# A change to a kernel

A Trainium2 kernel in raw Bass. Each change is traced through the code before it is run; then its result is given, and at the end why.

## The inputs

From the reference program:

~~~python
D_MODEL = 1024
BATCH = 1
SEQ = 512
DEPTH = 2
EPS = 1e-6
HEAD_DIM = 64
BRANCH_W = 512
N_BRANCH = 4
HG_HEADS = 8
HG_DK = 64
HG_DV = 64
HG_CHUNK = 64
MLA_HEADS = 8
MLA_Q_RANK = 256
MLA_KV_RANK = 128
MLA_NOPE = 64
MLA_ROPE = 32
MLA_V = 64
ROPE_BASE = 10000.0
MAX_POS_OFFSET = 4096
DIFF_HEADS = 4
DIFF_QK = 64
DIFF_V = 128
SWA_Q_HEADS = 8
SWA_KV_HEADS = 2
SWA_WINDOW = 128
Q_BLOCK = 128
N_EXPERTS = 16
N_GROUPS = 4
TOP_K = 2
D_FF_EXPERT = 256
IN_SPLITS = (
    HG_HEADS * HG_DK, HG_HEADS * HG_DK, HG_HEADS * HG_DV, HG_HEADS * HG_DV,
    MLA_Q_RANK, MLA_KV_RANK, MLA_ROPE,
    DIFF_HEADS * 2 * DIFF_QK, DIFF_HEADS * 2 * DIFF_QK, DIFF_HEADS * DIFF_V,
    SWA_Q_HEADS * HEAD_DIM, SWA_KV_HEADS * HEAD_DIM, SWA_KV_HEADS * HEAD_DIM,
    N_BRANCH * D_MODEL,
)
N_IN = sum(IN_SPLITS)
SPLIT_POINTS = tuple(sum(IN_SPLITS[:i + 1]) for i in range(len(IN_SPLITS) - 1))
kernel_name = 'hybrid_gated_hgrn2_mla_diff_swa_moe'
~~~

The reference program's inputs, by name, type and shape:

~~~text
x: float32 [1, 512, 1024]
c: float32 [1, 1024]
positions: int32 [1, 512]
ada_w: float32 [2, 1024, 6144]
ada_b: float32 [2, 6144]
norm_mix: float32 [2, 1024]
norm_ffn: float32 [2, 1024]
w_in: float32 [2, 1024, 8864]
hg_lb_logits: float32 [2, 512]
hg_onorm: float32 [2, 64]
mla_q_norm: float32 [2, 256]
mla_kv_norm: float32 [2, 128]
mla_w_uq: float32 [2, 256, 768]
mla_w_ukv: float32 [2, 128, 1024]
mla_qk_norm: float32 [2, 2, 96]
diff_qk_norm: float32 [2, 2, 64]
diff_lam: float32 [2, 4, 64]
diff_onorm: float32 [2, 128]
swa_qk_norm: float32 [2, 2, 64]
swa_sinks: float32 [2, 8]
w_branch: float32 [2, 4, 512, 1024]
w_out: float32 [2, 1024, 1024]
router_w: float32 [1024, 16]
router_bias: float32 [16]
moe_w_gate: float32 [2, 16, 1024, 256]
moe_w_up: float32 [2, 16, 1024, 256]
moe_w_down: float32 [2, 16, 256, 1024]
~~~

## The kernel

This version passes the check below. Parts that the changes do not touch are left out, as marked.

~~~python
import math
from contextlib import ExitStack, contextmanager
import numpy as np
import concourse.bass as bass
from concourse import mybir
from concourse.alu_op_type import AluOpType as ALU
F32, F32R, I32 = mybir.dt.float32, mybir.dt.float32r, mybir.dt.int32
ACT = mybir.ActivationFunctionType
AX = mybir.AxisListType.X
P = 128
D, S, DEPTH = 1024, 512, 2
NT, NC = S // P, D // P
EPS = 1e-6
HEADS, HD = 8, 64
QR, KVR, NOPE, ROPE = 256, 128, 64, 32
# ... lines 16 to 18 left out
BW, NB = 512, 4
NE, NG, FF = 16, 4, 256
PER = NE // NG
SLOT = 2048
RING = 4
GATES = 32
# ... lines 25 to 43 left out
ROW_AT = {}
# ... lines 45 to 49 left out
class Program:
    def __init__(self, eng, name, rate):
        self.eng, self.name, self.rate = eng, name, rate
        self.count, self.frames = {}, []
    def value(self, kind, sem, less=0):
        key = kind, sem.name
        v, fixed = None, self.count.get(key, 0) + (sem.name.rstrip("0123456789") in PRIMED) - less
        path = ()
        for loop, i, before in self.frames:
# ... lines 59 to 67 left out
    def mark(self, sem, n=1):
        key = "seen", sem.name
        self.count[key] = self.count.get(key, 0) + n
    def next(self, sem, n=1):
        self.mark(sem, n)
        return self.value("seen", sem)
    def so_far(self, sem):
        return self.value("seen", sem)
    def gives(self, sem, n=1):
        key = "sent", sem.name
        self.count[key] = self.count.get(key, 0) + n
        return n
    def given(self, sem, less=0):
        return self.value("sent", sem, less)
    @contextmanager
    def loop(self, name, n):
# ... lines 84 to 89 left out
        for key, c in done.items():
            self.rate[self.name, path, key] = c
            self.count[key] = self.count.get(key, 0) + c * n
class Sweep:
# ... lines 94 to 97 left out
    def head(self, n):
        h = n % self.per_tile
        return (h % 2) * 4 + h // 2 if self.kind == "swa" else h
# ... lines 101 to 104 left out
    def banks(self, n):
        return (6, 7) if self.kind == "diff" else (6 + n % 2,)
    def blocks(self, n):
        t = self.tile(n)
# ... lines 109 to 121 stand in the diff
    return [("ada", 4 * s + u + i) for i in range(2)]
RING_ORDER = ([("ada", n) for n in range(8)] + [(c, u) for c in ("hf", "hq", "hi", "hg") for u in range(2)]
# ... lines 124 to 132 stand in the diff
    n, j = divmod(l * len(RING_ORDER) + RING_ORDER.index(key), RING)
    return j, n
def split_place(l, key):
# ... lines 136 to 139 left out
AFTER = {("c", 0): ("c", 2), ("hg_y", 0): ("c", 3), ("up", 0): ("c", 4), ("turn", 0): ("c", 5), ("turn", 2): ("gate", 5),
         ("d", 0): ("d", 2), ("d", 1): ("gate", 7), ("d", 2): ("gate", 8)}
AFTER_UNIT = {"mla": {6: ("gate", 6), 18: ("d", 0)},
              "diff": {4: ("gate", 9), 7: ("gate", 10), 10: ("gate", 11), 13: ("gate", 12)},
              "swa": {1: ("gate", 13), 9: ("gate", 14), 17: ("gate", 15)}}
AFTER_SWEEP = {"mla": ("d", 1)}
LOW_AFTER = dict(AFTER)
LOW_AFTER["up", 1], LOW_AFTER["up", 3] = LOW_AFTER.pop(("turn", 0)), LOW_AFTER.pop(("turn", 2))
# ... lines 148 to 156 left out
def strewn(lag):
    units = NT * (LEVELS + 1)
    at = {}
    for i, key in enumerate([("gate", 1), ("gate", 2), ("gate", 3), ("gate", 4), ("c", 0), ("c", 1)]):
# ... lines 161 to 164 left out
def build(nc, a, out, rate):
    with ExitStack() as ctx:
# ... lines 167 to 172 left out
        ring = sb("ring", RING, SLOT)
        WH = sb("WH", 2, SLOT)
        X = sb("X", NC, S)
# ... lines 176 to 178 left out
        TM = sb("TM", NT, 1024)
        CM = sb("CM", NT, 416)
        DQK = sb("DQK", NT, 1024)
# ... lines 182 to 215 left out
        done = sb("done", 4)
# ... lines 217 to 240 left out
        spare = sb("spare", D)
        ps = ctx.enter_context(nc.psum_tensor("ps", [P, 8, 512], F32))
        def signal(name):
            return ctx.enter_context(nc.semaphore(name))
        def signals(name, n=2):
            return [signal(f"{name}{i}") for i in range(n)]
        filled, emptied, handed = (signals(n, 8) for n in ("filled", "emptied", "handed"))
        slot_loaded, slot_used = (signals(n, RING) for n in ("slot_loaded", "slot_used"))
# ... lines 249 to 252 left out
        expert_loaded, over_loaded = signals("expert_loaded", SLOTS), signals("over_loaded", AHEAD)
        (rows_gathered, rows_used, turned, turn_copied, gate_up_done, hidden_ready, down_done,
         y_ready, y_stored, mixed, mixed_turned) = (signals(n) for n in (
# ... lines 256 to 277 stand in the diff
             "h_copied", "h_stored", "routed", "expert_used", "silu_ready", "hidden_turned",
             "hidden_copied", "first_scaled", "mixed_used", "scaled", "summed", "act_high", "act_ready"))
        waited = signal("waited")
        h_dram = nc.dram_tensor("h_rows", (S, D), F32).ap()
        gate_dram = nc.dram_tensor("gate_logits", (GATES // 4, P, 4, S), F32).ap()
        x_dram = nc.dram_tensor("x_cols", (P, NC * S), F32).ap()
        y_dram = nc.dram_tensor("y_rows", (2 * S, D), F32).ap()
        block = ctx.enter_context(nc.Block())
        def row(name, lo=0, n=None):
            at, w = ROW_AT[name]
            return rows[:, at + lo:at + lo + (w if n is None else n)]
# ... lines 289 to 294 left out
        def heads(ap, n):
            return ap.rearrange("p (h d) -> p h d", h=n)
        def flat(ap):
            return ap.rearrange("p a b -> p (a b)")
# ... lines 299 to 322 left out
        swa_sq = flat(TM8[:, 5:7])[:, 0:640]
        sc = flat(SC[:, :, :])
        rt, rg = heads(sc[:, 3 * S:3 * S + 6 * NT * NE], 6), heads(sc[:, 3 * S + 6 * NT * NE:3 * S + 6 * NT * (NE + NG)], 6)
        ang, angk = SC[:, 1, 0:NT * HALF].rearrange("p (t h) -> p t h", t=NT), SC[:, 2, 0:2 * NT * HALF].rearrange(
            "p (a t h) -> p a t h", a=2, t=NT)
        y_tok = {"mla": Y[:, 3], "diff": flat(DQK[:, 0:2]).rearrange("p (t s) -> p t s", t=NT),
                 "swa": flat(DQK[:, 2:4]).rearrange("p (t s) -> p t s", t=NT)}
        probs = [[SC[:, 2 * i + j] for j in range(2)] for i in range(2)]
        probsT = [heads(SC[:, 4 + i], NT) for i in range(2)]
# ... lines 332 to 335 left out
        low = [rounded("ring", j * SLOT, SLOT) for j in range(RING)]
        Hc, Mc = ([x[:, k] for k in range(NC)] for x in (H, M3))
        M_r = chunks(rounded("M16", 0, NC * S))
        gates_out = {"hgrn": [sqkv[:, i * S:(i + 1) * S] for i in range(2)]}
# ... lines 340 to 345 stand in the diff
        w_ukv = [flat(Y[:, 1])[:, 1536:2048], SC[:, 5]]
        experts = ([flat(Y[:, b]) for b in range(NB)] + [ring[:, j] for j in range(RING)]
                   + [flat(x[:, 2 * i:2 * i + 2]) for x in (TM, DQK) for i in range(2)])
        h_tok = [sqkv[:, t * D:(t + 1) * D] for t in range(3)] + [flat(DVt[:, :, :])[:, 0:D]]
        rows_in = [M16[:, i * D:(i + 1) * D] for i in range(2)]
        rows_T = [heads(M16[:, (2 + i) * D:(3 + i) * D], NC) for i in range(2)]
        onehot = heads(sc[:, 0:2 * S], 2 * NT)
        where = [heads(sc[:, 2 * S + i * 2 * NT * BLOCKS:2 * S + (i + 1) * 2 * NT * BLOCKS], 2 * NT)
                 for i in range(2)]
        place_of, whole = heads(sc[:, 5 * S:5 * S + 2 * NT * NE], 2), heads(sc[:, 5 * S + 128:5 * S + 320], 3)
# ... lines 356 to 359 left out
        hidden_T = heads(sc[:, 4 * S:4 * S + FF], 2)
        y_rows = flat(CM[:, :, :])[:, 0:D], spare[:, 0:D]
        y_two = [heads(flat(Y[:, t]), 2) for t in range(NT)]
        acc = spare[:, 0:D], sc[:, 4 * S:]
# ... lines 364 to 367 left out
        def norm_of(step, t):
            if step == "hg_norm":
                return hgO[:, t], SC[:, 0], HEADS, HD
            if step == "c_norm":
                w, at = ((QR, 0), (KVR, QR))[t]
# ... lines 373 to 381 left out
        def _(eng):
            p = Program(eng, "sp", rate)
            def alone():
                eng.sem_inc(waited, 1)
            xd = a["x"].rearrange("b (t p) d -> p (b t) d", p=P)
            for t in range(NT):
                eng.dma_start(xin[:, t], xd[:, t]).then_inc(inputs_loaded, p.gives(inputs_loaded, 16))
            eng.dma_start(rw[:, :, :], a["router_w"].rearrange("(k p) e -> p k e", p=P)).then_inc(
                inputs_loaded, p.gives(inputs_loaded, 16))
            due = {}
            def gate_store(n):
                kind = max((k for k in FIRST_GATE if FIRST_GATE[k] <= n), key=FIRST_GATE.get)
                eng.wait_ge(gates_copied, p.next(gates_copied))
                alone()
                eng.dma_start(gate_dram[n // 4, :, n % 4], gates_out[kind][n % 2]).then_inc(
                    gates_stored[n % 2], p.gives(gates_stored[n % 2], 16))
            def load(key, parts):
                j, n = ring_place(l, key)
                for c in due.pop(n * RING + j - RING, ()):
                    gate_store(c)
                eng.wait_ge(slot_used[j], n + 1)
                alone()
                for dst, src in parts(j):
                    eng.dma_start(dst, src).then_inc(slot_loaded[j], p.gives(slot_loaded[j], 16))
            def layer(name, i):
                ap = a[name][bass.ds(i, 1)]
                return ap.rearrange("a b c -> (a b) c") if len(ap.shape) == 3 else ap
            def cols(w, c0, n):
                def parts(j):
                    src = w.rearrange("(k p) n -> p k n", p=P)
                    dst = ring[:, j, 0:NC * n].rearrange("p (k n) -> p k n", k=NC)
                    for h in range(4):
                        yield dst[:, 2 * h:2 * h + 2], src[:, 2 * h:2 * h + 2, bass.ds(c0, n)]
                return parts
            for l in range(DEPTH):
                eng.wait_ge(params_used, p.so_far(params_used))
                p.mark(params_used)
                for name, w in ROWS:
                    src = a[name][bass.ds(l, 1)]
                    if len(src.shape) == 3:
                        src = src.rearrange("a b c -> a (b c)")
                    eng.dma_start(row(name), src.partition_broadcast(P).rearrange("p a w -> p (a w)")).then_inc(
                        params_loaded, p.gives(params_loaded, 16))
                for lo, name, n in ((0, "ada_b", 48), (48, "norm_mix", NC), (56, "norm_ffn", NC)):
                    eng.dma_start(pcols[lo:lo + n, :],
                                         a[name][bass.ds(l, 1)].rearrange("a (k p) -> (a k) p", p=P)).then_inc(
                        params_loaded, p.gives(params_loaded, 16))
                w_in = layer("w_in", l)
                def branch(q):
                    def parts(j):
                        src = a["w_branch"][bass.ds(l, 1), q % NB].rearrange("a (k p) n -> p (a k) n", p=P)
# ... lines 433 to 438 stand in the diff
                    if key == ("c", 2):
                        eng.wait_ge(stage_done, p.next(stage_done))
# ... lines 441 to 471 stand in the diff
                        if kind == "gate":
                            j, n = ring_place(l, key)
                            due[n * RING + j] = (2 * i, 2 * i + 1)
                        load(key, cols(w_in, COL[FIRST[kind]] + i * 256, KVR + ROPE if kind == "ckv" else 256))
                p.mark(gates_used, 2)
                def expert(b, m):
                    s = (3 * b + m) % SLOTS
                    name = ("moe_w_gate", "moe_w_up", "moe_w_down")[m]
                    w = a[name].rearrange("l e (p k) n -> l e p (k n)", p=P)[bass.ds(l, 1), b]
                    eng.dma_start(experts[s], w.rearrange("a p x -> (a p) x")).then_inc(
                        expert_loaded[s], p.gives(expert_loaded[s], 16))
                eng.wait_ge(stage_done, p.next(stage_done))
                alone()
                for n in (*range(NB), *range(NB + RING, SLOTS)):
                    expert(n // 3, n % 3)
                for n in range(NB, NB + RING):
                    j = n - NB
                    eng.wait_ge(slot_used[j], len(range(j, (l + 1) * len(RING_ORDER), RING)) + 1)
                    alone()
# ... lines 491 to 510 left out
        def _(eng):
            p = Program(eng, "pe", rate)
            for sem in (*slot_used, *sq_used, *qk_used, *attn_used, *tile_used, *split_used):
                eng.sem_inc(sem, 1)
            def alone():
                eng.sem_inc(waited, 1)
            owed = []
            def later(sem):
                owed.append(sem)
# ... lines 520 to 522 left out
            def mm(o, lhsT, rhs, start=True, stop=True, last=False, transpose=False):
# ... lines 524 to 527 left out
                if owed and not last:
                    ins.then_inc(owed[0], p.gives(owed.pop(0)))
                return ins
            def turn(o, src, k=P, last=False):
# ... lines 532 to 535 left out
            def slot(key):
                j, n = ring_place(l, key)
                eng.wait_ge(slot_loaded[j], 64 * (n + 1))
# ... lines 539 to 557 left out
            def tokens(key, n=256, banks=(0, 2, 1, 3), order=range(NT)):
# ... lines 559 to 566 left out
                for sem in used:
                    later(sem)
            def features(key, banks, ready=None):
# ... lines 570 to 572 left out
                for n in range(2 * NC):
                    m, k = divmod(n, NC) if ready is None else (n % 2, n // 2)
                    if ready is not None and m == 0:
                        eng.wait_ge(h_ready, ready[k])
# ... lines 577 to 581 left out
                for sem in used:
                    later(sem)
            def gates(kind, n, units):
# ... lines 585 to 590 left out
                for at in range(lo, hi):
# ... lines 592 to 599 left out
                    if k == NC - 1:
                        ins.then_inc(gates_done, p.gives(gates_done))
                        if c % 2:
                            for sem in used:
                                later(sem)
            eng.wait_ge(constants_ready, p.next(constants_ready))
            eng.wait_ge(inputs_loaded, p.next(inputs_loaded, 80))
# ... lines 607 to 640 left out
            held = {}
# ... lines 642 to 683 left out
            def chunk_outputs(pr):
# ... lines 685 to 689 left out
                for c in range(NT):
# ... lines 691 to 693 left out
                    for h in range(2):
                        last = c == 3 and h == 1
                        ins = mm(o[:, h * HD:(h + 1) * HD], attnT[pr % 2][h][:, c], TM[:, c, pr * P + h * HD:pr * P + (h + 1) * HD], c == 0, c == 0 or h == 1, last=last)
                        if last:
                            ins.then_inc(filled[b], p.gives(filled[b]))
                            p.mark(emptied[b])
# ... lines 700 to 706 stand in the diff
                        last = k == 1
                        ins = mm(bank(f, 384), cT[:, k, tt(t)], w_uq[:, k, f * 384:(f + 1) * 384], k == 0, k == 1, last=last)
                        if last:
# ... lines 710 to 716 left out
            def mla_turn(t):
                qk = heads(qk_tile[t % 2], 2 * HEADS)
# ... lines 719 to 786 left out
            def section(b, s=0):
                free(b)
                eng.wait_ge(summed, p.next(summed))
# ... lines 790 to 795 left out
            def do(step, i):
# ... lines 797 to 828 left out
                elif step == "swa_turn":
                    eng.wait_ge(gained, p.next(gained, 4))
                    for t in range(NT):
# ... lines 832 to 839 left out
                        turn(ps[:, 3, 0:P], SQKV[:, t, 512:640], last=True).then_inc(
# ... lines 841 to 851 left out
            for l in range(DEPTH):
                free(0)
                eng.wait_ge(params_loaded, p.next(params_loaded, 48 + 16 * len(ROWS)))
                alone()
                turn(ps[:, 0, 0:NCOLP], pcols[0:NCOLP, :], k=NCOLP, last=True).then_inc(
# ... lines 857 to 860 left out
                for s in range(2):
                    section(1, s)
                ready = [p.next(h_ready) for _ in range(NC)]
# ... lines 864 to 876 left out
                    chunk_outputs(pr)
                later(stage_done)
                eng.wait_ge(gates_copied, p.next(gates_copied))
# ... lines 880 to 885 stand in the diff
                for g in range(2):
                    for br in range(NB):
                        wb, used = slot(("branch", g * NB + br))
                        wb = heads(wb, 4)
                        for j in range(4):
                            m = MERGE_BANKS[((g * NB + br) * 4 + j) % 3]
# ... lines 892 to 896 left out
                        later(used)
                        if g * NB + br in (3, 6):
                            section(4)
                ready = fresh()
                later(stage_done)
                for u in range(4):
                    *w, used = weights(("out", u))
# ... lines 904 to 910 left out
                    for sem in used:
                        later(sem)
# ... lines 913 to 915 left out
                for k in range(NC):
                    eng.wait_ge(h_ready, p.next(h_ready))
# ... lines 918 to 1063 left out
        def _(eng):
            p = Program(eng, "act", rate)
            def split_high(key, parts=None):
                j, n = ring_place(l, key)
                i, m = split_place(l, key)
                size, at = split_size(key), 0
                if parts is None or parts == 0:
                    eng.wait_ge(slot_loaded[j], 64 * (n + 1))
                    eng.wait_ge(split_used[i], m + 1)
                if parts is not None:
                    size, at = SLOT // 4, SLOT // 4 * parts
                act(high[i][:, at:at + size], ring[:, j, at:at + size], ACT.Copy).then_inc(
                    high_ready[i], p.gives(high_ready[i], 4 if parts is None else 1))
            def acts_high(src, dst, after=None):
                for x, y in zip(src, dst):
                    if after is not None:
                        eng.wait_ge(after, p.next(after))
                    act(y, x, ACT.Copy).then_inc(act_high, p.gives(act_high))
            for b in (2, 3, 6, 7):
                eng.sem_inc(emptied[b], 1)
                eng.sem_inc(handed[b], 1)
# ... lines 1085 to 1101 stand in the diff
            eng.wait_ge(scalar_step, p.given(scalar_step))
            act(lbw[:, 1], lbw[:, 1], ACT.Ln, bias=consts[:, 1:2]).then_inc(tables_ready, p.gives(tables_ready))
            eng.wait_ge(setup_ready, p.next(setup_ready))
# ... lines 1105 to 1117 left out
            def feature_norm(ready=False):
                for c in range(NC):
# ... lines 1120 to 1126 left out
                    act(SC[:, i], X[:, c], ACT.Square).then_inc(sq_ready[i], p.gives(sq_ready[i]))
                eng.wait_ge(filled[2], p.next(filled[2]))
                act(SC[:, 2], bank(2), ACT.Ln, scale=1.0 / D, bias=consts[:, 0:1]).then_inc(
# ... lines 1130 to 1132 left out
            def shift(at, to, sem):
                for c in range(NC):
                    eng.wait_ge(scaled, p.next(scaled))
                    act(to[c], H[:, c], ACT.Identity, bias=mod[:, at + c:at + c + 1]).then_inc(sem, p.gives(sem))
# ... lines 1137 to 1181 left out
            def do(step_, i):
# ... lines 1183 to 1208 left out
                elif step_ == "up":
# ... lines 1210 to 1212 left out
                    for f in range(2):
# ... lines 1214 to 1218 left out
                        act(heads(mlaV[:, i, f * 256:(f + 1) * 256], 4), kv[:, :, NOPE:], ACT.Copy).then_inc(
# ... lines 1220 to 1245 left out
            for l in range(DEPTH):
                exp_and_ln()
                eng.wait_ge(x_ready, p.so_far(x_ready))
                eng.dma_start(x_dram, flat(X[:, :, :])).then_inc(x_spilled, p.gives(x_spilled, 16))
                feature_norm()
                eng.wait_ge(lamsum_ready, p.next(lamsum_ready))
                act(lams[:, 2:4], lams[:, 0:2], ACT.Exp).then_inc(lamexp_ready, p.gives(lamexp_ready))
# ... lines 1253 to 1259 stand in the diff
                eng.wait_ge(decay_step, p.next(decay_step))
                act(L, fb, ACT.Abs).then_inc(scalar_step, p.gives(scalar_step))
                eng.wait_ge(scalar_step, p.given(scalar_step))
                act(L, L, ACT.Exp, scale=-1.0).then_inc(scalar_step, p.gives(scalar_step))
                eng.wait_ge(scalar_step, p.given(scalar_step))
                act(L, L, ACT.Ln, bias=consts[:, 1:2]).then_inc(log_ready, p.gives(log_ready))
                eng.wait_ge(decay_step, p.next(decay_step))
                act(kf, kf, ACT.Exp).then_inc(k_ready, p.gives(k_ready))
                split_high(("hi", 0))
                eng.wait_ge(decay_step, p.next(decay_step))
# ... lines 1270 to 1273 left out
                act(L, L, ACT.Ln, bias=consts[:, 1:2]).then_inc(log_ready, p.gives(log_ready))
# ... lines 1275 to 1282 left out
                for u in range(2):
                    for t in range(NT):
                        b = 2 + t % 2
                        eng.wait_ge(filled[b], p.next(filled[b]))
                        act(TM[:, t, 512 + u * 256:512 + (u + 1) * 256], bank(b, 256), ACT.Silu).then_inc(
# ... lines 1288 to 1334 left out
                for g in range(2):
                    for br in range(NB):
                        q = g * NB + br
                        eng.wait_ge(gates_loaded[q % 2], p.next(gates_loaded[q % 2], 16))
                        act(gates_in[q % 2], gates_in[q % 2], ACT.Sigmoid).then_inc(gates_ready, p.gives(gates_ready))
# ... lines 1340 to 1357 left out
                eng.wait_ge(h_ready, p.given(h_ready))
# ... lines 1359 to 1400 left out
            for t in range(NT):
                eng.wait_ge(handed[1], p.next(handed[1]))
                eng.dma_start(out.rearrange("b (t p) d -> p (b t) d", p=P)[:, t], xin[:, t]).then_inc(
                    out_stored, p.gives(out_stored, 16))
            eng.wait_ge(out_stored, p.given(out_stored))
        @block.vector
        def _(eng):
            p = Program(eng, "dve", rate)
            def acts_low(src, dst, hi):
# ... lines 1410 to 1439 stand in the diff
                    emptied[b], p.gives(emptied[b]))
            for b in (0, 1, 4, 5):
                eng.sem_inc(emptied[b], 1)
                eng.sem_inc(handed[b], 1)
            for sem in (params_used, x_ready):
                eng.sem_inc(sem, 1)
# ... lines 1446 to 1452 stand in the diff
            eng.wait_ge(vector_step, p.given(vector_step))
            v.scalar_tensor_tensor(out=lbw[:, 1], in0=lbw[:, 0], scalar=-1.0, in1=lbw[:, 0],
                                          op0=ALU.mult, op1=ALU.max).then_inc(
# ... lines 1456 to 1503 left out
            for c in range(NC):
                eng.wait_ge(filled[c % 2], p.next(filled[c % 2]))
                v.tensor_copy(X[:, c], bank(c % 2)).then_inc(
                    (handed if c == NC - 1 else emptied)[c % 2], p.gives((handed if c == NC - 1 else emptied)[c % 2]))
            def feature_norm(scale_at, norm_at, low=False):
# ... lines 1509 to 1512 left out
                for c in range(NC):
                    v.scalar_tensor_tensor(out=H[:, c], in0=X[:, c], scalar=gain[:, c:c + 1], in1=SC[:, 2],
                                           op0=ALU.mult, op1=ALU.mult).then_inc(scaled, p.gives(scaled))
                    if low and c:
                        h_low(c - 1)
# ... lines 1518 to 1524 stand in the diff
                x = x if len(x.shape) == 3 else heads(x, n)
                eng.wait_ge(squares_ready, p.next(squares_ready))
                tmp = tmp if len(tmp.shape) == 3 else heads(tmp, n)
# ... lines 1528 to 1536 left out
            def rowmax(s, n):
                t, h, w = s.tile(n), s.head(n), len(s.blocks(n)) * P
                bs = s.banks(n)
                for i, b in enumerate(bs):
                    eng.wait_ge(filled[b], p.next(filled[b]))
                    if s.kind == "swa":
# ... lines 1543 to 1574 left out
            def tile_out(s, t):
# ... lines 1576 to 1590 left out
                v.tensor_tensor(heads(dst, HEADS), bank3(b, HEADS, HD), spread(lrec[:, :], HD), ALU.mult).then_inc(
# ... lines 1592 to 1633 left out
            for l in range(DEPTH):
# ... lines 1635 to 1637 left out
                eng.wait_ge(params_loaded, p.next(params_loaded, 48 + 16 * len(ROWS)))
# ... lines 1639 to 1662 left out
                eng.wait_ge(lamexp_ready, p.next(lamexp_ready))
# ... lines 1664 to 1681 left out
                v.tensor_scalar(flat(hgK), flat(fb), -1.0, 0.0, ALU.mult, ALU.min).then_inc(
                    decay_step, p.gives(decay_step))
                eng.wait_ge(log_ready, p.next(log_ready))
# ... lines 1685 to 1692 left out
                v.tensor_tensor(flat(fb), flat(fb), flat(hgO), ALU.subtract).then_inc(
# ... lines 1694 to 1698 left out
                v.memset(flat(DQK[:, 0:2]), 0.0).then_inc(vector_step, p.gives(vector_step))
                v.memset(DQK[:, 3], 0.0).then_inc(vector_step, p.gives(vector_step))
                eng.wait_ge(log_ready, p.next(log_ready))
# ... lines 1702 to 1790 left out
                held = None
                for g in range(2):
                    for br in range(NB):
                        q = g * NB + br
                        eng.wait_ge(gates_ready, p.next(gates_ready))
                        for j in range(4):
# ... lines 1797 to 1799 left out
                            gate = gates_in[q % 2][:, j * S:(j + 1) * S]
# ... lines 1801 to 1803 left out
                            else:
                                eng.wait_ge(added[j % 2], p.so_far(added[j % 2]))
                                p.mark(added[j % 2])
# ... lines 1807 to 1816 stand in the diff
                        v.memset(done[:, 2:3], 0.0).then_inc(gates_used, p.gives(gates_used))
                        if q == 0:
                            v.memset(done[:, 3:4], 0.0).then_inc(params_used, p.gives(params_used))
                        if q in (3, 6):
                            section(4, (3 + q // 3) * NC)
# ... lines 1822 to 1824 left out
                eng.wait_ge(x_back, p.next(x_back, 16))
                for c in range(NC):
                    i = c % 2
                    eng.wait_ge(filled[i], p.next(filled[i]))
                    v.scalar_tensor_tensor(out=X[:, c], in0=bank(i), scalar=mod[:, 2 * NC + c:2 * NC + c + 1],
                                                     in1=X[:, c], op0=ALU.mult, op1=ALU.add).then_inc(
# ... lines 1831 to 1997 left out
        def _(eng):
            p = Program(eng, "pool", rate)
            def split_low(key, parts=None):
                j = ring_place(l, key)[0]
                i, m = split_place(l, key)
                size, at = split_size(key), 0
                if parts is not None:
                    size, at = SLOT // 4, SLOT // 4 * parts
                eng.wait_ge(high_ready[i], 4 * m + (4 if parts is None else parts + 1))
# ... lines 2007 to 2012 left out
            def alone():
                eng.sem_inc(waited, 1)
# ... lines 2015 to 2032 left out
            for lv in range(LEVELS):
                h = 1 << lv
                n = P // (2 * h)
                up = lmask[:, lv].rearrange("p (n a h) -> p n a h", n=n, a=2)[:, :, 1]
                eng.memset(up, 1.0).then_inc(pool_step, p.gives(pool_step))
# ... lines 2038 to 2092 left out
            def do(step_, i):
                if step_ == "hg_norm":
                    for t in range(NT):
                        o = hgO[:, t]
                        gains([(heads(o, HEADS), repeat(row("hg_onorm"), HEADS))],
                              lambda: eng.tensor_tensor(o, o, TM[:, t, 512:1024], ALU.mult).then_inc(
# ... lines 2099 to 2126 left out
            for l in range(DEPTH):
                p.mark(handed[2])
                eng.wait_ge(rows_ready, p.next(rows_ready))
# ... lines 2130 to 2232 left out
    for _ in range(2):
# ... lines 2234 to 2237 left out
~~~

## The check

Each version is built for the chip and then run in the instruction-level simulator with its race detector on. The run must end, and the outputs must be finite and agree with the reference within bounds. A version can fail by a data race, a semaphore race, a deadlock, NaN or inf, wrong values, a read of memory that it has not written, or a refusal by the build. The simulator fills memory that was never written with NaN and refuses most reads of bytes that still belong to an earlier tile.

## Change 1, to the kernel above

~~~diff
--- before.py
+++ after.py
@@ -109,13 +109,13 @@
         return list(range(max(t - 1, 0) if self.kind == "swa" else 0, t + 1))
 MLA, DIFF, SWA = Sweep("mla", HEADS), Sweep("diff", DH), Sweep("swa", HEADS)
 SCHEDULE = [("hg_norm", 0), ("c", 0), ("ada", 0), ("c", 1), ("hg_y", 0), ("c_norm", 0), ("ada", 1), ("c", 2),
-            ("section", 2), ("c_turn", 0), ("up", 0), ("c", 3), ("up", 1), ("turn", 0), ("c", 4),
-            ("up", 2), ("turn", 1), ("up", 3), ("turn", 2), ("ada", 2), ("c", 5), ("turn", 3),
+            ("c_turn", 0), ("up", 0), ("c", 3), ("up", 1), ("turn", 0), ("c", 4),
+            ("up", 2), ("turn", 1), ("up", 3), ("turn", 2), ("section", 2), ("ada", 2), ("c", 5), ("turn", 3),
             ("sweep", MLA), ("dif_norm", 0), ("d", 0), ("dif_norm", 1), ("ada", 3), ("d", 1), ("dif_norm", 2),
             ("d", 2), ("dif_norm", 3), ("mla_y", 0), ("swa_norm", 0), ("swa_norm", 1),
             ("swa_norm", 2), ("section", 3), ("swa_norm", 3), ("dif_turn", 0), ("swa_turn", 0),
             ("sweep", DIFF), ("dif_post", 0), ("sweep", SWA), ("dif_y", 0), ("swa_y", 0)]
-ADA_IN_MERGE = {0: 0, 1: 2, 3: 0, 4: 2}
+ADA_IN_MERGE = {0: 0, 1: 1, 3: 2, 4: 3}
 def gate_keys(kind):
     return [("gate", FIRST_GATE[kind] // 2 + i) for i in range(GATE_SLOTS[kind])]
 def ada_keys(s, u):
@@ -124,9 +124,8 @@
               + [("cq", 0), ("ckv", 0)] + gate_keys("hgrn")
               + [("c", 0), ("c", 1)] + ada_keys(2, 0) + [("c", 2), ("c", 3)] + ada_keys(2, 2)
               + [("c", 4), ("c", 5)] + ada_keys(3, 0) + gate_keys("mla")
-              + [("d", 0)] + ada_keys(3, 2) + [("d", 1), ("d", 2)] + gate_keys("diff") + gate_keys("swa")
-              + [key for q in range(2 * NB) for key in
-                 [("branch", q)] + (ada_keys(4 + q // 3, ADA_IN_MERGE[q]) if q in ADA_IN_MERGE else [])]
+              + [("d", 0), ("d", 1)] + ada_keys(3, 2) + [("d", 2)] + gate_keys("diff") + gate_keys("swa")
+              + [("branch", q) for q in range(2 * NB)]
               + [("out", u) for u in range(4)])
 SPLITS = [key for key in RING_ORDER if key[0] not in ("ada", "branch")]
 def ring_place(l, key):
@@ -256,22 +255,22 @@
              "rows_gathered", "rows_used", "turned", "turn_copied", "gate_up_done", "hidden_ready",
              "down_done", "y_ready", "y_stored", "mixed", "mixed_turned"))
         y_loaded = signals("y_loaded", NT)
-        (inputs_loaded, setup_loaded, params_loaded, out_stored) = (signal(n) for n in (
-            "inputs_loaded", "setup_loaded", "params_loaded", "out_stored"))
+        (inputs_loaded, seteven_loaded, params_loaded, out_stored) = (signal(n) for n in (
+            "inputs_loaded", "seteven_loaded", "params_loaded", "out_stored"))
         gates_stored, gates_loaded = signals("gates_stored"), signals("gates_loaded")
         vector_step, scalar_step, pool_step = (
             signal(n) for n in ("vector_step", "scalar_step", "pool_step"))
         (constants_ready, setup_ready, tables_ready, gates_done, gates_copied, gates_ready,
-         gates_used, stage_done, x_spilled, x_back, up_loaded,
-         params_used, rows_ready, lamsum_ready, lamexp_ready, h_high, h_ready, decay_step, log_ready,
+         gates_used, stage_done, x_spilled, x_back, even_loaded, odd_loaded,
+         params_used, rows_ready, lamsum_ready, lamexp_ready, h_ready, decay_step, log_ready,
          k_ready, b_ready, qin_ready, edec_ready, squares_ready,
          sums_ready, rms_ready, normed, gained, rowmax_ready, probs_ready, x_ready,
          h_copied, h_stored,
          routed, expert_used, silu_ready, hidden_turned, hidden_copied, first_scaled, mixed_used,
          scaled, summed, act_high, act_ready) = (signal(n) for n in (
              "constants_ready", "setup_ready", "tables_ready", "gates_done", "gates_copied",
-             "gates_ready", "gates_used", "stage_done", "x_spilled", "x_back", "up_loaded",
-             "params_used", "rows_ready", "lamsum_ready", "lamexp_ready", "h_high", "h_ready",
+             "gates_ready", "gates_used", "stage_done", "x_spilled", "x_back", "even_loaded", "odd_loaded",
+             "params_used", "rows_ready", "lamsum_ready", "lamexp_ready", "h_ready",
              "decay_step", "log_ready", "k_ready",
              "b_ready", "qin_ready", "edec_ready", "squares_ready", "sums_ready", "rms_ready",
              "normed", "gained", "rowmax_ready", "probs_ready", "x_ready",
@@ -340,6 +339,7 @@
         gates_out["mla"] = gates_out["diff"] = gates_out["swa"] = [
             flat(CM[:, :, :])[:, i * S:(i + 1) * S] for i in range(2)]
         gates_in = [flat(DVt[:, :, :]), sqkv[:, 0:4 * S]]
+        late_ada = [flat(x[:, 2 * i:2 * i + 2]) for x in (TM, DQK) for i in range(2)]
         act_hi = chunks(rounded("H", 0, NC * S))
         H_hi, H_lo = chunks(rounded("X", 0, NC * S)), act_hi
         w_uq = flat(Y[:, 1])[:, 0:1536].rearrange("p (k n) -> p k n", k=2)
@@ -433,6 +433,15 @@
                         for h in range(4):
                             yield ring[:, j, h * 512:(h + 1) * 512], src[:, h, bass.ds(q // NB * 512, 512)]
                     return parts
+                def gate_load(q):
+                    eng.dma_start(gates_in[q % 2], gate_dram[2 * (q % NB) + q // NB].rearrange("p c s -> p (c s)")).then_inc(
+                        gates_loaded[q % 2], p.gives(gates_loaded[q % 2], 16))
+                def late(i):
+                    for u in range(2):
+                        w = layer("ada_w", l).rearrange("(k p) n -> p k n", p=P)
+                        eng.dma_start(heads(late_ada[i % 2 * 2 + u], NC),
+                                      w[:, :, bass.ds(4 * D + (2 * i + u) * 256, 256)]).then_inc(
+                            (even_loaded, odd_loaded)[i % 2], p.gives((even_loaded, odd_loaded)[i % 2], 16))
                 FIRST = dict(hf="hf", hq="hq", hi="hi", hg="hg", cq="cq", ckv="ckv", c="dq", d="sq", gate="gate")
                 for key in RING_ORDER:
                     kind, i = key
@@ -441,31 +450,41 @@
                         alone()
                         uq, ukv = layer("mla_w_uq", l), layer("mla_w_ukv", l)
                         for k in range(2):
-                            eng.dma_start(w_uq[:, k], uq[k * P:(k + 1) * P, :]).then_inc(up_loaded, p.gives(up_loaded, 16))
+                            eng.dma_start(w_uq[:, k], uq[k * P:(k + 1) * P, :]).then_inc(even_loaded, p.gives(even_loaded, 16))
                             eng.dma_start(w_ukv[k], ukv[:, k * 512:(k + 1) * 512]).then_inc(
-                                up_loaded, p.gives(up_loaded, 16))
+                                even_loaded, p.gives(even_loaded, 16))
                     if kind == "ada":
                         load(key, cols(layer("ada_w", l), i * 256, 256))
                     elif kind == "branch":
+                        if i >= 4:
+                            eng.wait_ge(gates_used, p.next(gates_used))
+                            alone()
+                            gate_load(i - 2)
+                        if i == 4:
+                            eng.wait_ge(x_spilled, p.next(x_spilled, 16))
+                            alone()
+                            eng.dma_start(flat(X[:, :, :]), x_dram).then_inc(x_back, p.gives(x_back, 16))
                         load(key, branch(i))
-                        if i == 0:
-                            for at in sorted(due):
-                                for n in due.pop(at):
-                                    gate_store(n)
+                        if i == 3:
                             for n in range(2):
                                 eng.wait_ge(gates_stored[n], p.given(gates_stored[n]))
                                 alone()
                             eng.wait_ge(stage_done, p.next(stage_done))
                             alone()
-                        elif i >= 2:
+                            gate_load(0)
+                            gate_load(1)
+                            late(0)
+                            eng.wait_ge(stage_done, p.next(stage_done))
+                            alone()
+                            late(1)
+                        if i in (5, 6):
+                            late(i - 3)
+                    elif key == ("out", 0):
+                        for q in (6, 7):
                             eng.wait_ge(gates_used, p.next(gates_used))
                             alone()
-                        eng.dma_start(gates_in[i % 2], gate_dram[2 * (i % NB) + i // NB].rearrange("p c s -> p (c s)")).then_inc(
-                            gates_loaded[i % 2], p.gives(gates_loaded[i % 2], 16))
-                        if i == 2:
-                            eng.wait_ge(x_spilled, p.next(x_spilled, 16))
-                            alone()
-                            eng.dma_start(flat(X[:, :, :]), x_dram).then_inc(x_back, p.gives(x_back, 16))
+                            gate_load(q)
+                        load(key, cols(layer("w_out", l), 0, 256))
                     elif kind == "out":
                         load(key, cols(layer("w_out", l), i * 256, 256))
                     else:
@@ -700,7 +719,8 @@
                 later(attn_used[pr % 2])
             def up(t):
                 if t == 0:
-                    eng.wait_ge(up_loaded, p.next(up_loaded, 64))
+                    eng.wait_ge(even_loaded, p.next(even_loaded, 64))
+                    p.mark(even_loaded, 64)
                 for f in range(2):
                     free(f)
                     for k in range(2):
@@ -880,6 +900,7 @@
                 alone()
                 for step, i in SCHEDULE:
                     do(step, i)
+                later(stage_done)
                 for b in (2, 3):
                     eng.wait_ge(emptied[b], p.so_far(emptied[b]))
                     alone()
@@ -1085,17 +1106,17 @@
             act = nc.scalar.activation
             with nc.allow_non_contiguous_dma(reason="a few hundred parameters, once"):
                 eng.dma_start(cact[:, :], a["c"].rearrange("b (k p) -> p (b k)", p=P)).then_inc(
-                    setup_loaded, p.gives(setup_loaded, 16))
+                    seteven_loaded, p.gives(seteven_loaded, 16))
                 eng.dma_start(posi[:, :], a["positions"].rearrange("b (t p) -> p (b t)", p=P)).then_inc(
-                    setup_loaded, p.gives(setup_loaded, 16))
+                    seteven_loaded, p.gives(seteven_loaded, 16))
                 for i in range(2):
                     eng.dma_start(lbz[:, i], a["hg_lb_logits"][i].rearrange("(c p) -> p c", p=P)).then_inc(
-                        setup_loaded, p.gives(setup_loaded, 16))
+                        seteven_loaded, p.gives(seteven_loaded, 16))
             eng.dma_start(bias_row[:, :], a["router_bias"].rearrange("(a e) -> a e", a=1)
                                  .partition_broadcast(P).rearrange("p a e -> p (a e)")).then_inc(
-                setup_loaded, p.gives(setup_loaded, 16))
+                seteven_loaded, p.gives(seteven_loaded, 16))
             eng.wait_ge(constants_ready, p.next(constants_ready))
-            eng.wait_ge(setup_loaded, p.next(setup_loaded, 80))
+            eng.wait_ge(seteven_loaded, p.next(seteven_loaded, 80))
             act(cact[:, :], cact[:, :], ACT.Silu).then_inc(tables_ready, p.gives(tables_ready))
             eng.wait_ge(setup_ready, p.next(setup_ready))
             act(lbw[:, 1], lbw[:, 1], ACT.Exp, scale=-1.0).then_inc(scalar_step, p.gives(scalar_step))
@@ -1253,7 +1274,7 @@
                 for u in range(2):
                     split_high(("hf", u))
                 eng.wait_ge(x_spilled, p.given(x_spilled))
-                shift(0, H_hi, h_high)
+                shift(0, H_hi, act_high)
                 for u in range(2):
                     split_high(("hq", u))
                 L, fb, kf = flat(hgO), flat(hgB), flat(hgK)
@@ -1410,30 +1431,39 @@
                 for x, y, h in zip(src, dst, hi):
                     eng.wait_ge(act_high, p.next(act_high))
                     v.tensor_tensor(y, x, h.bitcast(F32), ALU.subtract).then_inc(act_ready, p.gives(act_ready))
-            def ada(section, u, s=0, ks=range(NC)):
+            def ada(section, u, s=0):
                 places = [ring_place(l, key) for key in ada_keys(section, u)]
-                js = [j for j, _ in places]
-                w = [ring[:, j].rearrange("p (k n) -> p k n", k=NC) for j in js]
+                for j, n in places:
+                    eng.wait_ge(slot_loaded[j], 64 * (n + 1))
+                weighed([ring[:, j] for j, _ in places], u, s, range(NC), [slot_used[j] for j, _ in places])
+                if u == 2:
+                    for j, n in places:
+                        eng.wait_ge(slot_used[j], n + 2)
+                    v.tensor_copy(done[:, s:s + 1], acc[s][:, 0:1]).then_inc(summed, p.gives(summed))
+            def ada_late(i, ks):
+                if ks[0] == 0:
+                    if i == 0:
+                        p.mark(even_loaded, 64)
+                    eng.wait_ge((even_loaded, odd_loaded)[i % 2], p.next((even_loaded, odd_loaded)[i % 2], 32))
+                weighed(late_ada[i % 2 * 2:i % 2 * 2 + 2], i % 2 * 2, 0, ks)
+                if ks[-1] == NC - 1 and i % 2:
+                        eng.wait_ge(vector_step, p.given(vector_step))
+                        v.tensor_copy(done[:, 0:1], acc[0][:, 0:1]).then_inc(summed, p.gives(summed))
+            def weighed(src, u, s, ks, used=None):
+                w = [heads(x, NC) for x in src]
                 part = [acc[s][:, (u + i) * 256:(u + i + 1) * 256] for i in range(2)]
-                if ks[0] == 0:
-                    for j, n in places:
-                        eng.wait_ge(slot_loaded[j], 64 * (n + 1))
                 for k in ks:
                     for i in range(2):
                         if k:
-                            eng.wait_ge(vector_step, p.given(vector_step, less=1 if k < NC - 1 else 1 - i))
+                            eng.wait_ge(vector_step, p.given(vector_step, less=1 if used is None or k < NC - 1 else 1 - i))
                             ins = v.scalar_tensor_tensor(out=part[i], in0=w[i][:, k], scalar=cact[:, k:k + 1],
                                                          in1=part[i], op0=ALU.mult, op1=ALU.add)
                         else:
                             ins = v.tensor_scalar(part[i], w[i][:, 0], cact[:, 0:1], None, ALU.mult)
-                        if k < NC - 1:
+                        if used is None or k < NC - 1:
                             ins.then_inc(vector_step, p.gives(vector_step))
                         else:
-                            ins.then_inc(slot_used[js[i]], 1)
-                if u == 2 and ks[-1] == NC - 1:
-                    for j, n in places:
-                        eng.wait_ge(slot_used[j], n + 2)
-                    v.tensor_copy(done[:, s:s + 1], part[0][:, 0:1]).then_inc(summed, p.gives(summed))
+                            ins.then_inc(used[i], 1)
             def section(b, s):
                 eng.wait_ge(filled[b], p.next(filled[b]))
                 v.tensor_tensor(mod[:, bass.ds(s, NC)], bank(b, NC), colT[:, bass.ds(s, NC)], ALU.add).then_inc(
@@ -1446,7 +1476,7 @@
             def alone():
                 eng.sem_inc(waited, 1)
             v = nc.vector
-            eng.wait_ge(setup_loaded, p.next(setup_loaded, 80))
+            eng.wait_ge(seteven_loaded, p.next(seteven_loaded, 80))
             eng.wait_ge(constants_ready, p.next(constants_ready))
             v.tensor_tensor(lbw[:, 0], lbz[:, 0], lbz[:, 1], ALU.subtract).then_inc(
                 vector_step, p.gives(vector_step))
@@ -1518,7 +1548,7 @@
                 if low:
                     h_low(NC - 1)
             def h_low(c):
-                eng.wait_ge(h_high, p.next(h_high))
+                eng.wait_ge(act_high, p.next(act_high))
                 v.scalar_tensor_tensor(out=H_lo[c], in0=H[:, c], scalar=mod[:, c:c + 1], in1=H_hi[c].bitcast(F32),
                                        op0=ALU.add, op1=ALU.subtract).then_inc(h_ready, p.gives(h_ready))
             def head_norm(x, tmp, n, d):
@@ -1807,10 +1837,10 @@
                                 v.tensor_tensor(SC[:, j], bank(i), gate, ALU.mult).then_inc(
                                     handed[i], p.gives(handed[i]))
                             if held is not None:
-                                ada(*held, 0, range(2 * j, 2 * j + 2))
+                                ada_late(held, range(2 * j, 2 * j + 2))
                         held = None
                         if q in ADA_IN_MERGE:
-                            held = 4 + q // 3, ADA_IN_MERGE[q]
+                            held = ADA_IN_MERGE[q]
                         for i in MERGE_BANKS:
                             sem = handed[i] if br else emptied[i]
                             eng.wait_ge(sem, p.given(sem))
~~~

### Trace

1. Hunks in order.
 - SCHEDULE: section 2 moves from before `("c_turn", 0)` to after `("turn", 2)`. ADA_IN_MERGE becomes {0: 0, 1: 1, 3: 2, 4: 3}.
 - RING_ORDER: `("d", 1)` goes before `ada_keys(3, 2)`; the eight merge ada keys go.
 - Semaphores: `up_loaded` becomes `even_loaded`, `odd_loaded` is new, `h_high` goes, `setup_loaded` becomes `seteven_loaded`.
 - `late_ada`: four views over TM and DQK.
 - SP: `gate_load`, `late`, new waits at branch 3 to 7 and out 0; `x_back` moves from branch 2 to branch 4.
 - PE: `even_loaded` in `up`, plus one more `later(stage_done)`.
 - ACT: `shift(0, H_hi, act_high)`.
 - DVE: `weighed`, `ada_late`; `h_low` waits on `act_high`; the copy before `summed` reads `acc[s][:, 0:1]`.

2. Names. Printed uses of `setup_loaded` are renamed at the producers (cact, posi, two lbz, bias_row: 5×16 = 80) and at both waits for 80. `up_loaded` and `h_high` have no printed use left. Whether an unprinted line keeps one cannot be seen. The semaphore total is unchanged.

3. Ring. The order loses 8 keys, a multiple of RING = 4, so layer 1 keeps the same starting slot. `split_place` goes by SPLITS, which drops ada and branch keys; the relative order of c, d, gate and out is unchanged. The expert wait uses `len(RING_ORDER)` and follows. Moving d1 ahead of two ada keys places d0, d1, ada, ada in four different slots, so DVE taking ada 3 before PE takes d1 blocks nobody.

4. Do all gate stores happen before branch 3's `gates_stored` wait? Let the last gate be at position G-1. Branch i is at G+i and its `load` pops `due` at G+i-4. Branch 0 pops G-4, branch 3 pops G-1. The test `if i == 3` follows `load`, so `p.given(gates_stored[n])` counts every store. The removed loop over `sorted(due)` is replaced by these pops.

5. `gates_used` on SP: branches 4 to 7 wait for 1, 2, 3, 4; out 0 waits for 5 and 6; `p.mark(gates_used, 2)` gives 8, matching eight q. `gate_load(i - 2)` at i = 4 is q = 2 after q = 0 released the same buffer; at out 0, q = 6 follows use of q = 4 and q = 7 follows q = 5. Counts and buffers agree.

6. `stage_done` on SP: c2, two at branch 3, one at experts, four a layer; formerly three. PE gains exactly one `later(stage_done)` after SCHEDULE. The owed increment rides on the next non-last matmul, which can be branch 0's first; that needs its slot and banks, not gates or late weights. SP, blocked inside branch 3, has already loaded branch 0. No cycle there.

7. Could the merge deadlock? DVE q = 0 needs gate 0, loaded at branch 3. q = 1 needs late 0, q = 2 needs late 1 and gate 2 (SP waits `gates_used` 1). q = 4 needs late 2, issued at branch 5 after count 2, and gate 4, issued at branch 6 after count 3. q = 5 needs late 3 (branch 6) and gate 5 (branch 7, count 4). q = 6 needs gate 6, after count 5. Each wait names an earlier q, so progress holds.

8. `even_loaded`: a layer gives 4×16 for the up weights, 32 for late 0 and 32 for late 2, 128 in all. PE takes 64 and marks 64. DVE marks 64, then waits for 96 and 128. Late 2 is issued only after `gates_used` 2, after DVE passed 96, so no later DMA can fill that count. The DMA page of the Trainium skill warns that two in-flight DMAs sharing a semaphore can satisfy a smaller count; here every wait asks for the sum of all that are in flight. `odd_loaded` takes 32, then 64, likewise.

9. `act_high` merged: ACT produces in program order, DVE is the printed consumer in both `h_low` and `acts_low`. The h increments come first in a layer, and both uses count through `p.next`. It remains a one-producer sequence.

10. Late data. TM is two 2048-word views and DQK two; `heads(..., NC)` gives 8 by 256, matching the DMA. Columns 4D + (2i+u)·256 run from 4096 to 6143, the same as the old `4 * s + u + i` keys for sections 4 and 5. `u = i % 2 * 2` gives accumulator columns 0 to 511, then 512 to 1023. Section 4 at q = 3 follows late 0 in q = 1 and late 1 in q = 2; late 2 begins in q = 4, after section's `filled` wait.

11. Is late 2's write over TM ordered with the last reads of late 0? In q = 1, j = 3 runs k = 6, 7; with `used is None` every instruction increments `vector_step`, and for i = 0 nothing waits for the last two. The release is `v.memset(done[:, 2:3], 0.0).then_inc(gates_used, ...)`, later on DVE. The VectorE page says the next op, unless it is one that is not held, does not start until the pipe empties, while warning that this is no read-after-write fence. Here a read precedes a DMA write, and the DMA follows the memset's completion, so the reads have finished on the engine's FIFO.

12. A second look at that reliance: in the old `ada`, `summed` waits only on the u = 2 slots while PE reads the u = 0 part too; for ring positions 0 to 3 in layer 0 no printed reload orders it. So the ordering rests on later DVE completion there as well, though the calls for section 0 are unprinted. That is support, not proof, for the race detector's view.

13. The new read `acc[s][:, 0:1]` is the u = 0 part. For sections 2 and 3 the `slot_loaded` wait of u = 2 follows SP's earlier `slot_used` waits on the u = 0 slots. For section 0, sixteen instructions, fourteen of them behind `vector_step` waits on later DVE work, lie between, so the short stale window described by the skill is passed. In `ada_late` the full `vector_step` wait precedes the copy.

14. Are TM and DQK free? DQK holds `y_tok` for diff and swa; late 1 waits for the new `stage_done`, whose matmul follows `dif_y` and `swa_y` on PE, and the TensorE page says matmuls complete in order. TM waits only for the second `stage_done`, which formerly released DVt and sqkv. Its increment is unprinted; printed TM uses (hgrn values, Silu gates, `swa_sq`) are before the SWA sweep. Experts overwrite TM and DQK after the merge's `stage_done`, which follows section 5 at q = 6 and its `summed` wait.

15. Moved section 2: `summed` from ada 1 is ready earlier, and ada 2 still follows section 2, so `acc[0]` is not overwritten early. X reload at branch 4 follows both `stage_done` waits, so it is later than before; `x_back` is still awaited before X is used.

16. No certain fault appears. The riskiest access is late 2's DMA into TM, closed by `gates_used` at branch 5 through the memset; next is late 0 into TM, resting on an unprinted `stage_done`. The forecast is a pass, with a data race the chief alternative.

Verdict before the run: it passes the check (chance of passing: 70 in 100).

### Result

The version passed the check.

## Why change 1 passed

A near version failed with a semaphore race:

~~~text
SemaphoreRace: DVE (I-19039) waits for semaphore $221 extra_loaded >= 96, which can be met by SP (I-520) (incremented it to 80), SP (I-521) (incremented it to 96) and also by SP (I-524) (incremented it to 112), SP (I-525) (incremented it to 128): on hardware the wait may pass after either.
~~~

From that version to this one (the hunks that bear on the fault; 7 others are left out):

~~~diff
--- before.py
+++ after.py
@@ -442,5 +442,5 @@
                         eng.dma_start(heads(late_ada[i % 2 * 2 + u], NC),
                                       w[:, :, bass.ds(4 * D + (2 * i + u) * 256, 256)]).then_inc(
-                            extra_loaded, p.gives(extra_loaded, 16))
+                            (even_loaded, odd_loaded)[i % 2], p.gives((even_loaded, odd_loaded)[i % 2], 16))
                 FIRST = dict(hf="hf", hq="hq", hi="hi", hg="hg", cq="cq", ckv="ckv", c="dq", d="sq", gate="gate")
                 for key in RING_ORDER:
@@ -720,6 +720,6 @@
             def up(t):
                 if t == 0:
-                    eng.wait_ge(extra_loaded, p.next(extra_loaded, 64))
-                    p.mark(extra_loaded, 128)
+                    eng.wait_ge(even_loaded, p.next(even_loaded, 64))
+                    p.mark(even_loaded, 64)
                 for f in range(2):
                     free(f)
@@ -1444,6 +1444,6 @@
                 if ks[0] == 0:
                     if i == 0:
-                        p.mark(extra_loaded, 64)
-                    eng.wait_ge(extra_loaded, p.next(extra_loaded, 32))
+                        p.mark(even_loaded, 64)
+                    eng.wait_ge((even_loaded, odd_loaded)[i % 2], p.next((even_loaded, odd_loaded)[i % 2], 32))
                 weighed(late_ada[i % 2 * 2:i % 2 * 2 + 2], i % 2 * 2, 0, ks)
                 if ks[-1] == NC - 1 and i % 2:
~~~

The easiest place to break is the pair of late weight loads at branch 3. SP issues `late(0)`, waits for `stage_done` again, then issues `late(1)`; nothing there makes DVE pass its wait for late 0 first.

In the near version both add to `extra_loaded`. Up weights bring it to 64 and late 0 to 96, so DVE's wait for 96 can also be met by increments of late 1. The message names SP I-520 and I-521 (to 80 and 96) against I-524 and I-525 (to 112 and 128), likely the two DMAs of late 0 and of late 1. The DMA skill page states the hazard: two DMAs in flight on one semaphore let a lower count pass before the earlier data has landed.

Here `(even_loaded, odd_loaded)[i % 2]` separates neighbours: late 0 takes even to 96, late 1 takes odd to 32. Reuse is ordered. `late(2)` follows the wait for `gates_used` 2, released after q = 1, where DVE waited for even 96; `late(3)` follows `gates_used` 3, after q = 2, where it waited for odd 32. The marks agree: up takes 64 and PE marks 64 more, DVE marks 64 and takes two of 32, 128 a layer each way.

On a chip. No chip run of this version is shown, and a pass in the simulator leaves that open.

The trace in hindsight. Step 8 decided it: it split the late loads by semaphore, cited the skill's warning and tied late 2 to `gates_used` 2, after DVE passed 96. It gave odd only "likewise"; late 3 after `gates_used` 3 completes that. Step 16 ranked the DMA into TM above this sharing, though the near run broke at the sharing. The pass settles, for this checker, the doubts of steps 11 and 12 about ordering by the completion of a later DVE instruction. Steps 2 and 14 rested on left-out lines: remaining uses of old names, and the second `stage_done` before TM is overwritten.

To carry over. When DMAs that are waited for separately share a counting semaphore, check for each wait below the final total that the next increment is issued only behind that wait or another wait for the DMAs it counts; alternating two semaphores does this only if each reuse is itself ordered behind such a wait.
